# A change to a kernel

A Trainium2 kernel in Tile. Each change is traced through the code before it is run; then its result is given, and at the end why.

## The inputs

From the reference program:

~~~python
D_MODEL = 1024
BATCH = 1
SEQ = 1024
DEPTH = 2
CTX_LEN = 256
GRID_W = 64
N_MIXERS = 4
MLP_HIDDEN = 4 * D_MODEL
N_MOD = 6
NORM_EPS = 1e-6
NEG_INF = -1e30
ATTN_HEADS = 16
ATTN_KV_HEADS = 4
ATTN_GROUP = ATTN_HEADS // ATTN_KV_HEADS
HEAD_DIM = D_MODEL // ATTN_HEADS
WINDOW = 128
ATTN_BLOCK = 128
ROPE_BASE = 10000.0
ROPE_AXIS_DIM = HEAD_DIM // 2
ROPE_FREQS = ROPE_AXIS_DIM // 2
GLA_HEADS = 4
GLA_KEY_DIM = D_MODEL // 2
GLA_VAL_DIM = D_MODEL
GLA_DK = GLA_KEY_DIM // GLA_HEADS
GLA_DV = GLA_VAL_DIM // GLA_HEADS
GLA_GATE_RANK = 16
GLA_TAU = 16.0
SCAN_CHUNK = 64
RWKV_HEAD_SIZE = 64
RWKV_HEADS = D_MODEL // RWKV_HEAD_SIZE
RWKV_DECAY_RANK = 64
RWKV_AAA_RANK = 64
RWKV_GATE_RANK = 128
RWKV_LN_EPS = 64e-5
L2_EPS = 1e-12
HGRN_EXPAND = 128
HGRN_HEADS = D_MODEL // HGRN_EXPAND
HGRN_FORGET_DIM = HGRN_HEADS * HGRN_EXPAND
HGRN_IN_DIM = D_MODEL // HGRN_HEADS
N_ATTN_LAYERS = (DEPTH + 3) // N_MIXERS
N_GLA_LAYERS = (DEPTH + 2) // N_MIXERS
~~~

The reference program's inputs, by name, type and shape:

~~~text
x: float32 [1, 1024, 1024]
c: float32 [1, 1024]
ctx: float32 [1, 256, 1024]
c_ctx: float32 [1024]
w_mod: float32 [2, 1024, 6144]
b_mod: float32 [2, 6144]
g_pre_mix: float32 [2, 1024]
g_post_mix: float32 [2, 1024]
g_pre_mlp: float32 [2, 1024]
g_post_mlp: float32 [2, 1024]
w_mlp_in: float32 [2, 1024, 4096]
w_mlp_out: float32 [2, 4096, 1024]
attn_w_qkv: float32 [1, 1024, 1536]
attn_w_o: float32 [1, 1024, 1024]
attn_sink: float32 [1, 16]
gla_w_in: float32 [1, 1024, 3072]
gla_w_gate_down: float32 [1, 2, 1024, 16]
gla_w_gate_up: float32 [1, 2, 16, 512]
gla_gate_bias: float32 [1, 2, 512]
gla_g_norm: float32 [1, 256]
gla_w_o: float32 [1, 1024, 1024]
rwkv_mix: float32 [0, 6, 1024]
rwkv_w_rkv: float32 [0, 3, 1024, 1024]
rwkv_w0: float32 [0, 2, 1024]
rwkv_w_down: float32 [0, 2, 1024, 64]
rwkv_w_up: float32 [0, 2, 64, 1024]
rwkv_a0: float32 [0, 2, 1024]
rwkv_a_down: float32 [0, 2, 1024, 64]
rwkv_a_up: float32 [0, 2, 64, 1024]
rwkv_g_down: float32 [0, 1024, 128]
rwkv_g_up: float32 [0, 128, 1024]
rwkv_k_k: float32 [0, 1024]
rwkv_k_a: float32 [0, 1024]
rwkv_r_k: float32 [0, 16, 64]
rwkv_ln_w: float32 [0, 1024]
rwkv_ln_b: float32 [0, 1024]
rwkv_w_o: float32 [0, 1024, 1024]
hgrn_w_in: float32 [0, 1024, 3072]
hgrn_w_f: float32 [0, 2, 1024, 1024]
hgrn_lb: float32 [2, 1024]
hgrn_g_norm: float32 [0, 128]
hgrn_w_o: float32 [0, 1024, 1024]
~~~

## The kernel

This version passes the check below. Parts that the changes do not touch are left out, as marked.

~~~python
import math
from contextlib import ExitStack
import numpy as np
import concourse.bass as bass
import concourse.tile as tile
from concourse import mybir
from concourse.masks import make_identity
F32 = mybir.dt.float32
F32R = mybir.dt.float32r
AF = mybir.ActivationFunctionType
ALU = mybir.AluOpType
PSUM = bass.MemoryType.PSUM
DRAM = bass.MemoryType.DRAM
P = 128
D = 1024
KT = D // P
SEQ = 1024
CTX = 256
NC_T = CTX // P
NL_T = SEQ // P
NT = NC_T + NL_T
HID = 4096
HEADS = 16
KVH = 4
HD = 64
GRID_W = 64
EPS = 1e-6
BIG = 1e30
GH = 4
DK = 128
DV = 256
RANK = 16
TAU = 16.0
SLOTS = 46
class Acts:
    def __init__(self, kb, groups):
        self.kb, self.groups = kb, groups
        self.at = {i: (g, n) for g, grp in enumerate(groups) for n, i in enumerate(grp)}
        self.slots = [None] * len(groups)
    def alloc(self, g):
        if self.slots[g] is None:
            w = P * len(self.groups[g])
            per = 1024 // w
            self.slots[g] = [
                [self.kb.u((P, per, w), F32R, f"a{part}") for _ in range(KT // per)] for part in "hl"
            ]
        return self.slots[g]
    def pieces(self, i):
        g, n = self.at[i]
        sl = self.alloc(g)
        per = KT // len(sl[0])
        ts = slice(P * n, P * (n + 1))
        return [(per * j, per * (j + 1), sl[0][j][:, :, ts], sl[1][j][:, :, ts]) for j in range(len(sl[0]))]
    def group(self, g, k):
        sl = self.slots[g]
        per = KT // len(sl[0])
        return tuple(sl[part][k // per][:, k % per, :] for part in range(2))
    def tile(self, i, k):
        g, n = self.at[i]
        return tuple(a[:, P * n : P * (n + 1)] for a in self.group(g, k))
class Backbone:
    def __init__(self, es, tc, t, out):
        self.tc, self.nc, self.t, self.out = tc, tc.nc, t, out
        self.n = 0
        self.cp = es.enter_context(tc.tile_pool(name="cp", bufs=1))
        self.sm = es.enter_context(tc.tile_pool(name="sm", bufs=4))
        self.up = es.enter_context(tc.tile_pool(name="up", bufs=SLOTS))
        self.hp = es.enter_context(tc.tile_pool(name="hp", bufs=4))
        self.pp = es.enter_context(tc.tile_pool(name="pp", bufs=1, space=PSUM))
        self.dp = es.enter_context(tc.tile_pool(name="dp", bufs=1, space=DRAM))
    def nm(self, s):
        self.n += 1
        return f"{s}_{self.n}"
    def u(self, shape=(P, 1024), dt=F32, s="u"):
        free = int(np.prod(shape[1:]))
        tl = self.up.tile([P, 1024], dt, tag="u", name=self.nm(s))
        if len(shape) == 3:
            return tl[:, :free].rearrange("p (a b) -> p a b", a=shape[1])
        return tl[:, :free]
    def half(self, s="h", dt=F32):
        return self.hp.tile([P, 512], dt, tag="half", name=self.nm(s))
    def small(self, w, s="sm"):
        return self.sm.tile([P, w], F32, tag=f"s{w}", name=self.nm(s), bufs=8)
    def const(self, shape, s, dt=F32, tag=None):
        return self.cp.tile(list(shape), dt, tag=tag or s, name=s)
    def ps2(self, s="s"):
        return self.pp.tile([P, 1024], F32, tag="s", name=self.nm(s), bufs=2)
    def ps1(self, s="b"):
        return self.pp.tile([P, 512], F32, tag="b", name=self.nm(s), bufs=4)
    def split(self, src, hi, lo):
        self.nc.scalar.copy(hi, src)
        self.nc.vector.tensor_tensor(lo, src, hi.bitcast(F32), op=ALU.subtract)
    def weight(self, srcs, s="w"):
        raw = self.u(s=s + "r")
        for sl, ap in srcs:
            dst = raw[sl] if not callable(sl) else sl(raw)
            self.nc.sync.dma_start(dst, ap)
        hi, lo = self.u(dt=F32R, s=s + "h"), self.u(dt=F32R, s=s + "l")
        self.split(raw, hi, lo)
        return hi, lo
    def mm3(self, out, a, b, start, stop):
        mm = self.nc.tensor.matmul
        mm(out, a[0], b[0], start=start, stop=False)
        mm(out, a[0], b[1], start=False, stop=False)
        mm(out, a[1], b[0], start=False, stop=stop)
    def rstd(self, ss, w, inv_n):
        nc = self.nc
        r = self.small(w, "rs")
        nc.gpsimd.tensor_scalar(r, ss, inv_n, EPS, ALU.mult, ALU.add)
        nc.gpsimd.tensor_tensor(r, r, self.mhalf[:, :w], op=ALU.pow)
        return r
    def consts(self):
        nc, t = self.nc, self.t
        self.ident = self.const([P, P], "ident")
        make_identity(nc, self.ident)
        self.mhalf = self.const([P, 4], "mhalf")
        nc.gpsimd.memset(self.mhalf, -0.5)
        rows = self.half("rows")[:40, :P]
        nc.sync.dma_start(rows[0:16, :], t["g_pre_mix"].rearrange("l (k p) -> (l k) p", p=P))
        nc.sync.dma_start(rows[16:32, :], t["g_pre_mlp"].rearrange("l (k p) -> (l k) p", p=P))
        nc.sync.dma_start(rows[32:40, :], t["gla_gate_bias"].rearrange("o d (k p) -> (o d k) p", p=P))
        crow = self.half("crow")[:16, :P]
        nc.sync.dma_start(crow[0:8, :], t["c"].rearrange("o (k p) -> (o k) p", p=P))
        nc.sync.dma_start(crow[8:16, :], t["c_ctx"].rearrange("(k p) -> k p", p=P))
        nc.scalar.activation(crow, crow, AF.Silu)
        pc = self.ps1()
        nc.tensor.transpose(pc[:, 0:16], crow, self.ident[:16, :16])
        nc.tensor.transpose(pc[:, 16:56], rows, self.ident[:40, :40])
        self.cT = self.const([P, KT, 32], "cT")
        nc.gpsimd.memset(self.cT, 0.0)
        nc.vector.tensor_copy(self.cT[:, :, 0:2], pc[:, 0:16].rearrange("p (s k) -> p k s", s=2))
        self.cols = self.const([P, 40], "cols")
        nc.vector.tensor_copy(self.cols, pc[:, 16:56])
    def mod_start(self, l, g):
        nc, t = self.nc, self.t
        st = {"l": l, "g": g, "k": 0, "ps": self.ps1("mod")}
        return st
    def mod_step(self, st):
        nc = self.nc
        k, g, l = st["k"], st["g"], st["l"]
        wm = []
        for h in range(2):
            raw = self.u(s="wm")
            c0 = 2048 * g + 1024 * h
            nc.sync.dma_start(raw, self.t["w_mod"][l, P * k : P * (k + 1), c0 : c0 + 1024])
            wm.append(raw)
        for j in range(4):
            nc.tensor.matmul(
                st["ps"][32 * j : 32 * (j + 1), :],
                self.cT[:, k, :],
                wm[j // 2][:, 512 * (j % 2) : 512 * (j % 2 + 1)],
                start=(k == 0),
                stop=(k == KT - 1),
                tile_position=(0, 32 * j),
            )
        st["k"] += 1
        if st["k"] == KT:
            self.mod_end(st)
    def mod_end(self, st):
        nc, t = self.nc, self.t
        l, g = st["l"], st["g"]
        rows = self.half("brow")
# ... lines 163 to 168 left out
        nc.vector.tensor_add(m, st["ps"], rows)
# ... lines 170 to 189 left out
    def modcols(self, l, which, shift, scale):
        nc = self.nc
        G = self.const([P, 2, KT], f"G{l}{which}")
        S = self.const([P, 2, KT], f"S{l}{which}")
# ... lines 194 to 199 left out
        return G, S
    def gate_rows(self, l, which, s):
        nc = self.nc
        gm = self.gm[l, 1 + which]
        row = self.u(s="grow")
        for j in range(2):
            r = 32 * (2 * which + j) + s
            pb = self.ps1("grow")
            nc.tensor.matmul(pb, self.ident[:, r : r + 1].to_broadcast([P, P]), gm, start=True, stop=True)
            nc.scalar.copy(row[:, 512 * j : 512 * (j + 1)], pb)
        return row
    def pre_norm(self, x, l, which, s, dst):
        nc = self.nc
        G, S = self.pre[l, which]
        xn = self.u(s="xn")
        ss = self.small(1, "ss")
        nc.scalar.activation(xn, x, AF.Square, accum_out=ss)
        r = self.rstd(ss, 1, 1.0 / D)
        nc.vector.tensor_scalar(xn, x, r, None, ALU.mult)
        h = self.u((P, KT, P), s="h")
        for q in range(2):
            pt = self.ps1("xt")
            for k in range(4):
                kk = 4 * q + k
                nc.tensor.transpose(pt[:, P * k : P * (k + 1)], xn[:, P * kk : P * (kk + 1)], self.ident)
            for k in range(4):
                kk = 4 * q + k
                src = pt[:, P * k : P * (k + 1)]
                sc, sh = G[:, s, kk : kk + 1], S[:, s, kk : kk + 1]
                if k % 2 == 0:
                    nc.scalar.activation(h[:, kk, :], src, AF.Identity, scale=sc, bias=sh)
                else:
                    nc.vector.tensor_scalar(h[:, kk, :], src, sc, sh, ALU.mult, ALU.add)
        for k0, k1, hi, lo in dst:
            self.split(h[:, k0:k1, :], hi, lo)
    def post_norm(self, y, x, grow):
        nc = self.nc
        o = self.u(s="xo")
        ss = self.small(1, "ss")
        nc.scalar.activation(o, y, AF.Square, accum_out=ss)
        r = self.rstd(ss, 1, 1.0 / D)
        nc.vector.scalar_tensor_tensor(o, y, r, grow, ALU.mult, ALU.mult)
        nc.gpsimd.tensor_tensor(o, o, x, op=ALU.add)
        return o
    def x_in(self, i):
        t = self.t
        x = self.u(s="x")
        src = t["ctx"][0, P * i : P * (i + 1), :] if i < NC_T else t["x"][0, P * (i - NC_T) : P * (i - NC_T + 1), :]
        self.nc.sync.dma_start(x, src)
        return x
    def attn_consts(self):
        nc, t = self.nc, self.t
        self.rope = self.const([P, 2, NL_T, 32], "rope")
# ... lines 253 to 255 left out
        self.nsink = self.const([P, HEADS], "nsink")
        nc.vector.tensor_scalar(self.nsink, sk, -1.0, None, ALU.mult)
        self.mask = self.const([P, 768], "mask")
# ... lines 259 to 269 left out
        q, kv = [], []
# ... lines 271 to 278 left out
    def qkv_tile(self, i, h, wq, wkv):
        nc = self.nc
        pq, pkv = self.ps2("q"), self.ps1("kv")
        for k in range(KT):
            a = h.tile(i, k)
            for n in range(2):
                sl = slice(512 * n, 512 * (n + 1))
                self.mm3(pq[:, sl], a, (wq[k][0][:, sl], wq[k][1][:, sl]), k == 0, k == KT - 1)
            self.mm3(pkv, a, wkv[k], k == 0, k == KT - 1)
        q = self.u(s="q")
        for p in range(2):
            nc.scalar.activation(
                q[:, 512 * p : 512 * (p + 1)].rearrange("p (i b d) -> p i b d", i=4, b=2),
                pq[:, 512 * p : 512 * (p + 1)].rearrange("p (b i d) -> p i b d", b=2, i=4),
                AF.Copy,
                scale=-(HD**-0.5),
            )
        kv = self.half("k")
        nc.scalar.copy(kv, pkv)
        v = self.v[i // 4][:, i % 4, :]
        nc.gpsimd.tensor_copy(v, kv[:, 256:512])
        k_ = kv[:, 0:256]
        if i >= NC_T:
            q, k_ = self.rotate(q, 16, i - NC_T), self.rotate(k_, 4, i - NC_T)
        qT = self.u((P, 8, P), s="qT")
        for g in range(2):
            pt = self.ps1("qt")
            for c in range(4):
                cc = 4 * g + c
                nc.tensor.transpose(pt[:, P * c : P * (c + 1)], q[:, P * cc : P * (cc + 1)], self.ident)
            dst = qT[:, 4 * g : 4 * (g + 1), :]
            src = pt.rearrange("p (a b) -> p a b", a=4)
            if g == 0:
                nc.vector.tensor_copy(dst, src)
            else:
                nc.scalar.copy(dst, src)
        self.qT[i] = qT
        pt = self.ps1("kt")
        for p in range(2):
            nc.tensor.transpose(pt[:, P * p : P * (p + 1)], k_[:, P * p : P * (p + 1)], self.ident)
        for p in range(2):
            nc.vector.tensor_copy(self.kslice(p, i, 1), pt[:, P * p : P * (p + 1)])
    def kslice(self, p, i, n):
        if i < NC_T:
            return self.kTc[:, p, P * i : P * (i + n)]
        return self.kTl[p][:, P * (i - NC_T) : P * (i - NC_T + n)]
    def rotate(self, x, nh, b):
        nc = self.nc
        o = self.u(s="rot") if nh == 16 else self.half("rk")[:, :256]
        w = 32 * nh
        t1 = self.half("t1")[:, :w]
        t2 = self.half("t2")[:, :w]
        def half(ap, i):
            v = ap.rearrange("p (g two f) -> p g two f", two=2, f=16)[:, :, i, :]
            return v.rearrange("p (h a) f -> p h a f", a=2)
        def tab(c):
            v = self.rope[:, c, b, :].rearrange("p (a f) -> p a f", a=2)
            return v.unsqueeze(1).to_broadcast([P, nh, 2, 16])
        def tmp(tt):
            return tt.rearrange("p (h a f) -> p h a f", a=2, f=16)
        x1, x2 = half(x, 0), half(x, 1)
        nc.vector.tensor_tensor(tmp(t1), x1, tab(0), op=ALU.mult)
        nc.vector.tensor_tensor(tmp(t2), x2, tab(1), op=ALU.mult)
        nc.vector.tensor_tensor(half(o, 0), tmp(t1), tmp(t2), op=ALU.subtract)
        t3 = self.half("t3")[:, :w]
        t4 = self.half("t4")[:, :w]
        nc.gpsimd.tensor_tensor(tmp(t3), x2, tab(0), op=ALU.mult)
        nc.gpsimd.tensor_tensor(tmp(t4), x1, tab(1), op=ALU.mult)
        nc.gpsimd.tensor_tensor(half(o, 1), tmp(t3), tmp(t4), op=ALU.add)
        return o
    def attend(self, i):
        nc = self.nc
        qT = self.qT[i]
        lat = i >= NC_T
        b = i - NC_T
        k0, k1 = (max(b - 1, 0), min(b + 2, NL_T)) if lat else (0, 0)
        nloc = P * (k1 - k0)
        off = 512 - nloc
        w = nloc + CTX
        if not lat:
            mask = self.mask[:, 384:640]
        elif b == NL_T - 1:
            mask = self.mask.rearrange("p (a k) -> p a k", a=2)[:, :, 0:256]
        else:
            mask = self.mask[:, 384 - nloc : 640]
        ktiles = [NC_T + k for k in range(k0, k1)] + list(range(NC_T))
        oT = self.u((P, 8, P), s="oT")
        for p in range(2):
            probs = [[None] * 4 for _ in range(2)]
            nm, sums = self.small(8, "nm"), self.small(8, "sum")
            for i4 in range(4):
                ps = [self.ps2("sc") for _ in range(2)]
                for part in range(2):
                    for e in range(2):
                        m = (part + e) % 2
                        rows = slice(64 * e, 64 * (e + 1))
                        om = slice(64 * m, 64 * (m + 1))
                        lhsT = qT[rows, 4 * p + i4, om]
                        if lat:
                            nc.tensor.matmul(
                                ps[e][om, off:512], lhsT, self.kTl[p][rows, P * k0 : P * k1], start=True, stop=True
                            )
                    for e in range(2):
                        m = (part + e) % 2
                        rows = slice(64 * e, 64 * (e + 1))
                        om = slice(64 * m, 64 * (m + 1))
                        lhsT = qT[rows, 4 * p + i4, om]
                        nc.tensor.matmul(ps[e][om, 512:768], lhsT, self.kTc[rows, p, :], start=True, stop=True)
                for e in range(2):
                    head = (2 * p + e) * 4 + i4
                    c = 4 * e + i4
                    pr = self.u(s="pr")[:, :w]
                    def like(ap):
                        return ap if len(mask.shape) == 2 else ap.rearrange("p (a k) -> p a k", a=2)
                    nc.vector.tensor_tensor_reduce(
                        out=like(pr), in0=like(ps[e][:, off:768]), in1=mask, scale=1.0,
                        scalar=self.nsink[:, head : head + 1],
                        op0=ALU.add, op1=ALU.min, accum_out=nm[:, c : c + 1],
                    )
                    nc.scalar.activation(
                        pr, pr, AF.Exp, bias=nm[:, c : c + 1], scale=-1.0, accum_out=sums[:, c : c + 1]
                    )
                    probs[e][i4] = pr
            den = self.small(8, "den")
            nc.vector.tensor_sub(den, nm, self.nsink[:, 8 * p : 8 * (p + 1)])
            nc.scalar.activation(den, den, AF.Exp)
            nc.vector.tensor_add(den, den, sums)
            nc.vector.reciprocal(den, den)
            for e in range(2):
                for i4 in range(4):
                    c = 4 * e + i4
                    pr = probs[e][i4]
                    nc.gpsimd.tensor_scalar(pr, pr, den[:, c : c + 1], None, ALU.mult)
            po = self.ps1("o")
            nk = len(ktiles)
            for kt, tile_i in enumerate(ktiles):
                pT = self.u((P, 2, 512), s="pT")
                for e in range(2):
                    pt = self.ps1("pt")
                    for i4 in range(4):
                        nc.tensor.transpose(
                            pt[:, P * i4 : P * (i4 + 1)], probs[e][i4][:, P * kt : P * (kt + 1)], self.ident
                        )
                    if e == 0:
                        nc.vector.tensor_copy(pT[:, e, :], pt)
                    else:
                        nc.scalar.copy(pT[:, e, :], pt)
                for e in range(2):
                    g = 2 * p + e
                    nc.tensor.matmul(
                        po[64 * e : 64 * (e + 1), :],
                        self.v[tile_i // 4][:, tile_i % 4, HD * g : HD * (g + 1)],
                        pT[:, e, :],
                        start=(kt == 0),
                        stop=(kt == nk - 1),
                    )
            nc.scalar.copy(oT[:, 4 * p : 4 * (p + 1), :], po.rearrange("p (a b) -> p a b", a=4))
        self.oT[i] = oT
    def o_weights_attn(self):
        w = self.t["attn_w_o"][0].rearrange("(p b i d) n -> p i b d n", p=2, b=2, i=4)
        res = []
        for p in range(2):
            for i4 in range(4):
                srcs = [(slice(64 * e, 64 * (e + 1)), w[p, i4, e]) for e in range(2)]
                res.append(self.weight(srcs, "wo"))
        return res
    def out_proj(self, o, wo):
        py = self.ps2("y")
        for n in range(2):
            sl = slice(512 * n, 512 * (n + 1))
            for k in range(KT):
                self.mm3(py[:, sl], (o[0][:, k, :], o[1][:, k, :]), (wo[k][0][:, sl], wo[k][1][:, sl]), k == 0, k == KT - 1)
        return py
# ... lines 452 to 456 left out
        def load_in(n):
            c0 = P * n
            src = w_in[:, c0 : c0 + P].rearrange("(k p) n -> p k n", p=P)
            return self.weight([(lambda r: r.rearrange("p (k n) -> p k n", k=KT), src)], "wi")
        def load_out(n):
            return self.weight([(slice(None), w_out[P * n : P * (n + 1), :])], "wu")
        acc = {}
        nxt = load_in(0)
# ... lines 465 to 504 left out
    def gla_consts(self):
# ... lines 506 to 515 left out
        self.after = self.const([P, P], "after", mybir.dt.int32)
# ... lines 517 to 523 left out
        self.fac = [self.const([P, 2, NT], f"fac{h}") for h in range(GH)]
        self.ogd = [self.dp.tile([P, D], F32, name=f"ogd{i}") for i in range(NL_T)]
# ... lines 526 to 535 left out
    def gla_head_weights(self, c0):
        src = self.t["gla_w_in"][0][:, c0 : c0 + P].rearrange("(k p) n -> p k n", p=P)
        hi, lo = self.weight([(lambda r: r.rearrange("p (k n) -> p k n", k=KT), src)], "wh")
        return [(hi[:, P * k : P * (k + 1)], lo[:, P * k : P * (k + 1)]) for k in range(KT)]
    def rows_proj(self, h, i, w):
        pv = self.ps1("rp")
        for k in range(KT):
            self.mm3(pv, h.tile(i, k), w[k], k == 0, k == KT - 1)
        return pv
    def gla_v(self, h, i, w, hp):
        if i % 2 == 0:
            self.gv[hp, i // 2] = self.u((P, 2, 512), s="gv")
        self.nc.scalar.copy(self.gv[hp, i // 2][:, i % 2, :], self.rows_proj(h, i, w))
    def gla_og(self, h, i, w, n):
        nc = self.nc
        og = self.half("og")
        nc.scalar.activation(og, self.rows_proj(h, i, w), AF.Silu)
        og3 = og.rearrange("p (a v) -> p a v", a=2)
        nc.gpsimd.tensor_tensor(og3, og3, self.gnorm.unsqueeze(1).to_broadcast([P, 2, DV]), op=ALU.mult)
        nc.sync.dma_start(self.ogd[i - NC_T][:, 512 * n : 512 * (n + 1)], og)
    def gla_down(self, h):
        nc, t = self.nc, self.t
        raw = self.u((P, KT, P), s="gd")
        nc.gpsimd.memset(raw, 0.0)
        for d in range(2):
            src = t["gla_w_gate_down"][0, d].rearrange("(k p) r -> p k r", p=P)
            for o in (0, 32):
                nc.sync.dma_start(raw[:, :, o + RANK * d : o + RANK * (d + 1)], src)
# ... lines 564 to 587 left out
    def chunks(g):
        return slice(0, 2) if g == 0 else slice(4 * g - 2, 4 * g + 2)
    def gla_gates(self, head, g):
        nc = self.nc
        w = CTX if g == 0 else 512
# ... lines 593 to 626 left out
        return res
    def gla_head(self, h, head, wk, wq):
        nc = self.nc
        if head % 2 == 0:
# ... lines 631 to 654 left out
        mid, tot, fac = self.mid[head], self.tot[head], self.fac[head]
# ... lines 656 to 663 left out
        nc.scalar.activation(fac, fac, AF.Exp, scale=1.0 / TAU)
    def kchunk(self, head, d, i):
        if i < NC_T:
            return self.gkc[head // 2][:, 2 * (head % 2) + d, P * i : P * (i + 1)]
        return self.lat_chunk(self.gk[head], d, i)
    @staticmethod
    def lat_chunk(pair, d, i):
        g, n = divmod(i - NC_T, 4)
        return pair[g][:, d, P * n : P * (n + 1)]
    def gla_update(self, hp, d, i):
        nc = self.nc
        pt = self.ps1("kT")
        for e in range(2):
            nc.tensor.transpose(pt[:, P * e : P * (e + 1)], self.kchunk(2 * hp + e, d, i), self.ident)
        kt = self.half("kt")[:, : 2 * P]
        nc.scalar.copy(kt, pt[:, : 2 * P])
        pu = self.ps1("U")
        v = self.gv[hp, i // 2][:, i % 2, :]
        for e in range(2):
            sl = slice(DV * e, DV * (e + 1))
            nc.tensor.matmul(pu[:, sl], kt[:, P * e : P * (e + 1)], v[:, sl], start=True, stop=True)
        return pu
    def gla_step(self, hp, d, prev, i, q, r):
        for e in range(2):
            sl = slice(DV * e, DV * (e + 1))
            fac = self.fac[2 * hp + e][:, d, prev : prev + 1]
            self.nc.gpsimd.tensor_scalar(r[:, sl], q[:, sl], fac, None, ALU.mult)
    def gla_add(self, hp, d, i, r):
        pu = self.gla_update(hp, d, i)
        q = self.half("Q")
        if r is None:
            self.nc.vector.tensor_copy(q, pu)
        else:
            self.nc.vector.tensor_add(q, r, pu)
        return q
    def gla_backward(self, hp):
        order = list(reversed(range(NC_T))) + list(reversed(range(NC_T, NT)))
        states, q = {}, None
        for n, i in enumerate(order):
            r = None
            if n:
                if i < NC_T:
                    r = self.half("Rb")
                else:
                    if (i - NC_T) % 2 == 1:
                        pair = self.u((P, 2, 512), s="Rb")
                    r = pair[:, (i - NC_T) % 2, :]
                    states[i] = r
                self.gla_step(hp, 1, order[n - 1], i, q, r)
            if n < NT - 1:
                q = self.gla_add(hp, 1, i, r)
        return states
    def gla_forward(self, hp, back, done):
        nc = self.nc
        q = None
        for i in range(NT):
            r = None
            if i:
                r = self.half("Rf")
                self.gla_step(hp, 0, i - 1, i, q, r)
            if i >= NC_T:
                pa = self.ps1("A")
                pa4 = pa.rearrange("p (e d t) -> p e d t", e=2, d=2)
                for e in range(2):
                    head = 2 * hp + e
                    for d in range(2):
                        nc.tensor.matmul(
                            pa4[:, e, d, :], self.kchunk(head, d, i), self.lat_chunk(self.gq[head], d, i), start=True, stop=True
                        )
                am = self.half("Am")[:, : 2 * P].rearrange("p (e t) -> p e t", e=2)
                nc.vector.tensor_tensor(
                    am, pa4[:, :, 1, :], self.twice.unsqueeze(1).to_broadcast([P, 2, P]), op=ALU.mult
                )
                nc.vector.copy_predicated(
                    am, self.after.unsqueeze(1).to_broadcast([P, 2, P]), pa4[:, :, 0, :]
                )
                po = self.ps1("oo")
                v = self.gv[hp, i // 2][:, i % 2, :]
                for e in range(2):
                    head = 2 * hp + e
                    sl = slice(DV * e, DV * (e + 1))
                    nc.tensor.matmul(po[:, sl], self.lat_chunk(self.gq[head], 1, i), back[i][:, sl], start=True, stop=False)
                    nc.tensor.matmul(po[:, sl], am[:, e, :], v[:, sl], start=False, stop=False)
                    nc.tensor.matmul(po[:, sl], self.lat_chunk(self.gq[head], 0, i), r[:, sl], start=False, stop=True)
                done(i, po)
            if i < NT - 1:
                q = self.gla_add(hp, 0, i, r)
    def gla_out(self, i, o0, o1):
        nc = self.nc
        sg = self.u(s="sg")
        nc.sync.dma_start(sg, self.ogd[i - NC_T])
        on = self.u(s="on")
        ss = self.small(4, "ss4")
        for hd in range(GH):
            src = (o0, o1)[hd // 2][:, DV * (hd % 2) : DV * (hd % 2 + 1)]
            sl = slice(DV * hd, DV * (hd + 1))
            nc.scalar.activation(on[:, sl], src, AF.Square, accum_out=ss[:, hd : hd + 1])
        r = self.rstd(ss, 4, 1.0 / DV)
        for hd in range(GH):
            src = (o0, o1)[hd // 2][:, DV * (hd % 2) : DV * (hd % 2 + 1)]
            sl = slice(DV * hd, DV * (hd + 1))
            nc.vector.scalar_tensor_tensor(on[:, sl], src, r[:, hd : hd + 1], sg[:, sl], ALU.mult, ALU.mult)
        hi, lo = self.u((P, KT, P), F32R, "oh"), self.u((P, KT, P), F32R, "ol")
        for g in range(2):
            pt = self.ps1("oT")
            for k in range(4):
                kk = 4 * g + k
                nc.tensor.transpose(pt[:, P * k : P * (k + 1)], on[:, P * kk : P * (kk + 1)], self.ident)
            sl = slice(4 * g, 4 * (g + 1))
            self.split(pt.rearrange("p (a b) -> p a b", a=4), hi[:, sl, :], lo[:, sl, :])
        return hi, lo
    def stream(self, i):
        return 1 if i < NC_T else 0
    def run(self):
        nc, t = self.nc, self.t
        self.mt, self.gm, self.pre = {}, {}, {}
        self.qT, self.oT = {}, {}
        self.consts()
        st = self.mod_start(0, 0)
        for _ in range(KT):
# ... lines 784 to 786 left out
        self.attn_consts()
        xs = [self.x_in(0), self.x_in(1)]
        wq, wkv = self.qkv_weights()
        self.kTc = self.u((P, 2, CTX), s="kTc")
        self.kTl = [self.u(s="kTl") for _ in range(2)]
        self.v = [self.u((P, 4, 256), s="v") for _ in range(3)]
        st = self.mod_start(0, 1)
        for i in range(NT):
            x = xs.pop(0)
            h = Acts(self, [[i]])
            self.pre_norm(x, 0, 0, self.stream(i), h.pieces(i))
            if i + 2 < NT:
                xs.append(self.x_in(i + 2))
            self.qkv_tile(i, h, wq, wkv)
            if i >= 2:
                self.mod_step(st)
        st = self.mod_start(0, 2)
        for i in range(NT):
            self.attend(i)
            if i < KT:
                self.mod_step(st)
        wo = self.o_weights_attn()
        rows = [self.gate_rows(0, 0, s) for s in range(2)]
        x1d = [self.dp.tile([P, D], F32, name=f"x1d{i}") for i in range(NT)]
        h1 = Acts(self, groups)
        for i in range(NT):
            x = self.x_in(i)
            hi, lo = self.u((P, KT, P), F32R, "oh"), self.u((P, KT, P), F32R, "ol")
            self.split(self.oT[i], hi, lo)
            y = self.out_proj((hi, lo), wo)
            x1 = self.post_norm(y, x, rows[self.stream(i)])
            nc.sync.dma_start(x1d[i], x1)
            self.pre_norm(x1, 0, 1, self.stream(i), h1.pieces(i))
        mods = []
        def mod_next():
            if not mods or mods[-1]["k"] == KT:
                mods.append(self.mod_start(1, len(mods)))
            self.mod_step(mods[-1])
        first = {}
        def gla_first():
            first["rows"] = [self.gate_rows(0, 1, s) for s in range(2)]
            first["wv"] = self.gla_col_weights(1024)
        hooks = [[mod_next] * (2 if b < 9 else 1) for b in range(15)] + [[gla_first]]
        x2d = [self.dp.tile([P, D], F32, name=f"x2d{i}") for i in range(NL_T)]
# ... lines 831 to 841 left out
        lat = range(NC_T, NT)
# ... lines 843 to 847 left out
        o0 = {}
        def keep(i, po):
            if (i - NC_T) % 2 == 0:
                o0["pair"] = self.u((P, 2, 512), s="o0")
            o0[i] = o0["pair"][:, (i - NC_T) % 2, :]
            nc.scalar.copy(o0[i], po)
        for head in range(2):
            self.gla_head(h2, head, self.gla_head_weights(P * 4 + P * head), self.gla_head_weights(P * head))
        back = self.gla_backward(0)
        self.gla_forward(0, back, keep)
        wv = self.gla_col_weights(1536)
        for i in range(NT):
            self.gla_v(h2, i, wv, 1)
        for head in range(2, 4):
            self.gla_head(h2, head, self.gla_head_weights(P * 4 + P * head), self.gla_head_weights(P * head))
        back = self.gla_backward(1)
        w = t["gla_w_o"][0]
        wo = [self.weight([(slice(None), w[P * k : P * (k + 1), :])], "wo") for k in range(KT)]
        row = self.gate_rows(1, 0, 0)
        x3d = [self.dp.tile([P, D], F32, name=f"x3d{i}") for i in range(NL_T)]
        h3 = Acts(self, lat_groups)
        def close(i, po):
            oT = self.gla_out(i, o0[i], po)
            y = self.out_proj(oT, wo)
            x = self.u(s="x2")
            nc.sync.dma_start(x, x2d[i - NC_T])
            x3 = self.post_norm(y, x, row)
            nc.sync.dma_start(x3d[i - NC_T], x3)
            self.pre_norm(x3, 1, 1, 0, h3.pieces(i))
        self.gla_forward(1, back, close)
        last = {}
        def last_rows():
            last["row"] = self.gate_rows(1, 1, 0)
        def finish1(i, y):
            x = self.u(s="x3")
            nc.sync.dma_start(x, x3d[i - NC_T])
            x4 = self.post_norm(y, x, last["row"])
            nc.sync.dma_start(self.out[0, P * (i - NC_T) : P * (i - NC_T + 1), :], x4)
        self.mlp(1, h3, [[] for _ in range(15)] + [[last_rows]], finish1)
def backbone(tc, t, out):
    with ExitStack() as es:
        Backbone(es, tc, t, out).run()
def rope_tables():
    f = np.arange(16, dtype=np.float32)
    inv = np.float32(10000.0) ** (-f * np.float32(2.0) / np.float32(32.0))
    pos = np.arange(SEQ)
    row, col = (pos // GRID_W).astype(np.float32), (pos % GRID_W).astype(np.float32)
    ang = np.concatenate([row[:, None] * inv, col[:, None] * inv], axis=1).astype(np.float32)
    return np.stack([np.cos(ang), np.sin(ang)]).astype(np.float32)
_INS = [
# ... lines 898 to 901 left out
def kernel(**inputs):
# ... lines 903 to 907 left out
    t = {
        n[3:]: nc.dram_tensor(n, a.shape, mybir.dt.from_np(a.dtype), kind="ExternalInput").ap()
        for n, a in arrays.items()
    }
    out = nc.dram_tensor("out_0", (1, SEQ, D), F32, kind="ExternalOutput").ap()
# ... lines 913 to 917 left out
~~~

## The check

Each version is built for the chip and then run in the instruction-level simulator with its race detector on. The run must end, and the outputs must be finite and agree with the reference within bounds. A version can fail by a data race, a semaphore race, a deadlock, NaN or inf, wrong values, a read of memory that it has not written, or a refusal by the build. The simulator fills memory that was never written with NaN and refuses most reads of bytes that still belong to an earlier tile. Tile gives a tile its slot at its first write; tiles of one tag take their slots in the order in which the code first writes them, while other ready work may be reordered; a deadlock over slots is found when the kernel is built. The race detector takes semaphore waits and drains, with what follows from them, as order. Queue order serves between TensorE's matmuls and transposes, except in the row-tile case below; on another engine it does not order a compute instruction's write after an earlier compute instruction's read, whatever the distance. It also counts as data races, when nothing orders them, two engines on one PSUM bank and 32-partition quadrant, reads included; two matmuls from different row tiles of one tiling mode into one bank and quadrant; and two Pool instructions in which different Q7 cores both read or both write the same 16 partitions, the cores being counted from each operand's start partition. A wait on an engine's compute instruction covers its earlier compute instructions. Most reads of SBUF or PSUM bytes last written under another tensor's name are refused, padding included.

## Change 1, to the kernel above

~~~diff
--- before.py
+++ after.py
@@ -31,7 +31,7 @@
 DV = 256
 RANK = 16
 TAU = 16.0
-SLOTS = 46
+SLOTS = 45
 class Acts:
     def __init__(self, kb, groups):
         self.kb, self.groups = kb, groups
@@ -65,7 +65,7 @@
         self.cp = es.enter_context(tc.tile_pool(name="cp", bufs=1))
         self.sm = es.enter_context(tc.tile_pool(name="sm", bufs=4))
         self.up = es.enter_context(tc.tile_pool(name="up", bufs=SLOTS))
-        self.hp = es.enter_context(tc.tile_pool(name="hp", bufs=4))
+        self.hp = es.enter_context(tc.tile_pool(name="hp", bufs=6))
         self.pp = es.enter_context(tc.tile_pool(name="pp", bufs=1, space=PSUM))
         self.dp = es.enter_context(tc.tile_pool(name="dp", bufs=1, space=DRAM))
     def nm(self, s):
@@ -122,7 +122,12 @@
         crow = self.half("crow")[:16, :P]
         nc.sync.dma_start(crow[0:8, :], t["c"].rearrange("o (k p) -> (o k) p", p=P))
         nc.sync.dma_start(crow[8:16, :], t["c_ctx"].rearrange("(k p) -> k p", p=P))
-        nc.scalar.activation(crow, crow, AF.Silu)
+        nc.scalar.preload_act_table_set("natural_log_exp_and_others")
+        sg = self.half("sg")[:16, :P]
+        nc.scalar.activation(sg, crow, AF.Exp, scale=-1.0)
+        nc.vector.tensor_scalar(sg, sg, 1.0, None, ALU.add)
+        nc.vector.reciprocal(sg, sg)
+        nc.vector.tensor_mul(crow, crow, sg)
         pc = self.ps1()
         nc.tensor.transpose(pc[:, 0:16], crow, self.ident[:16, :16])
         nc.tensor.transpose(pc[:, 16:56], rows, self.ident[:40, :40])
@@ -208,30 +213,33 @@
             nc.tensor.matmul(pb, self.ident[:, r : r + 1].to_broadcast([P, P]), gm, start=True, stop=True)
             nc.scalar.copy(row[:, 512 * j : 512 * (j + 1)], pb)
         return row
-    def pre_norm(self, x, l, which, s, dst):
+    def pre_norm(self, x, l, which, s, dst, inplace=False):
         nc = self.nc
         G, S = self.pre[l, which]
-        xn = self.u(s="xn")
+        xn = x if inplace else self.u(s="xn")
         ss = self.small(1, "ss")
-        nc.scalar.activation(xn, x, AF.Square, accum_out=ss)
+        junk = dst[0][2] if inplace else xn.rearrange("p (a b) -> p a b", a=KT)
+        nc.scalar.activation(junk, x.rearrange("p (a b) -> p a b", a=KT), AF.Square, accum_out=ss)
         r = self.rstd(ss, 1, 1.0 / D)
         nc.vector.tensor_scalar(xn, x, r, None, ALU.mult)
-        h = self.u((P, KT, P), s="h")
         for q in range(2):
             pt = self.ps1("xt")
             for k in range(4):
                 kk = 4 * q + k
                 nc.tensor.transpose(pt[:, P * k : P * (k + 1)], xn[:, P * kk : P * (kk + 1)], self.ident)
+            h = self.half("h").rearrange("p (k t) -> p k t", k=4)
             for k in range(4):
                 kk = 4 * q + k
                 src = pt[:, P * k : P * (k + 1)]
                 sc, sh = G[:, s, kk : kk + 1], S[:, s, kk : kk + 1]
                 if k % 2 == 0:
-                    nc.scalar.activation(h[:, kk, :], src, AF.Identity, scale=sc, bias=sh)
+                    nc.scalar.activation(h[:, k, :], src, AF.Identity, scale=sc, bias=sh)
                 else:
-                    nc.vector.tensor_scalar(h[:, kk, :], src, sc, sh, ALU.mult, ALU.add)
-        for k0, k1, hi, lo in dst:
-            self.split(h[:, k0:k1, :], hi, lo)
+                    nc.vector.tensor_scalar(h[:, k, :], src, sc, sh, ALU.mult, ALU.add)
+            for k0, k1, hi, lo in dst:
+                a, b = max(k0, 4 * q), min(k1, 4 * q + 4)
+                if a < b:
+                    self.split(h[:, a - 4 * q : b - 4 * q, :], hi[:, a - k0 : b - k0, :], lo[:, a - k0 : b - k0, :])
     def post_norm(self, y, x, grow):
         nc = self.nc
         o = self.u(s="xo")
@@ -293,13 +301,12 @@
                 AF.Copy,
                 scale=-(HD**-0.5),
             )
-        kv = self.half("k")
-        nc.scalar.copy(kv, pkv)
-        v = self.v[i // 4][:, i % 4, :]
-        nc.gpsimd.tensor_copy(v, kv[:, 256:512])
-        k_ = kv[:, 0:256]
+        k_ = self.half("k")[:, 0:256]
+        nc.scalar.copy(k_, pkv[:, 0:256])
+        nc.scalar.copy(self.v[i // 4][:, i % 4, :], pkv[:, 256:512])
         if i >= NC_T:
-            q, k_ = self.rotate(q, 16, i - NC_T), self.rotate(k_, 4, i - NC_T)
+            self.rotate(q, 16, i - NC_T)
+            self.rotate(k_, 4, i - NC_T)
         qT = self.u((P, 8, P), s="qT")
         for g in range(2):
             pt = self.ps1("qt")
@@ -324,10 +331,7 @@
         return self.kTl[p][:, P * (i - NC_T) : P * (i - NC_T + n)]
     def rotate(self, x, nh, b):
         nc = self.nc
-        o = self.u(s="rot") if nh == 16 else self.half("rk")[:, :256]
         w = 32 * nh
-        t1 = self.half("t1")[:, :w]
-        t2 = self.half("t2")[:, :w]
         def half(ap, i):
             v = ap.rearrange("p (g two f) -> p g two f", two=2, f=16)[:, :, i, :]
             return v.rearrange("p (h a) f -> p h a f", a=2)
@@ -337,103 +341,128 @@
         def tmp(tt):
             return tt.rearrange("p (h a f) -> p h a f", a=2, f=16)
         x1, x2 = half(x, 0), half(x, 1)
+        t3 = self.half("t3")[:, :w]
+        nc.gpsimd.tensor_tensor(tmp(t3), x1, tab(1), op=ALU.mult)
+        t1, t2 = self.half("t1")[:, :w], self.half("t2")[:, :w]
         nc.vector.tensor_tensor(tmp(t1), x1, tab(0), op=ALU.mult)
         nc.vector.tensor_tensor(tmp(t2), x2, tab(1), op=ALU.mult)
-        nc.vector.tensor_tensor(half(o, 0), tmp(t1), tmp(t2), op=ALU.subtract)
-        t3 = self.half("t3")[:, :w]
-        t4 = self.half("t4")[:, :w]
-        nc.gpsimd.tensor_tensor(tmp(t3), x2, tab(0), op=ALU.mult)
-        nc.gpsimd.tensor_tensor(tmp(t4), x1, tab(1), op=ALU.mult)
-        nc.gpsimd.tensor_tensor(half(o, 1), tmp(t3), tmp(t4), op=ALU.add)
-        return o
-    def attend(self, i):
-        nc = self.nc
-        qT = self.qT[i]
-        lat = i >= NC_T
+        nc.gpsimd.tensor_tensor(x2, x2, tab(0), op=ALU.mult)
+        nc.vector.tensor_tensor(x1, tmp(t1), tmp(t2), op=ALU.subtract)
+        nc.gpsimd.tensor_tensor(x2, x2, tmp(t3), op=ALU.add)
+    def block(self, i):
+        if i < NC_T:
+            return 0, 0, CTX, self.mask[:, 384:640], list(range(NC_T))
         b = i - NC_T
-        k0, k1 = (max(b - 1, 0), min(b + 2, NL_T)) if lat else (0, 0)
+        k0, k1 = max(b - 1, 0), min(b + 2, NL_T)
         nloc = P * (k1 - k0)
-        off = 512 - nloc
-        w = nloc + CTX
-        if not lat:
-            mask = self.mask[:, 384:640]
-        elif b == NL_T - 1:
+        if b == NL_T - 1:
             mask = self.mask.rearrange("p (a k) -> p a k", a=2)[:, :, 0:256]
         else:
             mask = self.mask[:, 384 - nloc : 640]
-        ktiles = [NC_T + k for k in range(k0, k1)] + list(range(NC_T))
-        oT = self.u((P, 8, P), s="oT")
-        for p in range(2):
-            probs = [[None] * 4 for _ in range(2)]
-            nm, sums = self.small(8, "nm"), self.small(8, "sum")
+        return k0, k1, nloc + CTX, mask, [NC_T + k for k in range(k0, k1)] + list(range(NC_T))
+    def scores(self, st, i4):
+        nc = self.nc
+        i, p = st["i"], st["p"]
+        qT = self.qT[i]
+        k0, k1, w, mask, _ = self.block(i)
+        off = 768 - w
+        ps = [self.ps2("sc") for _ in range(2)]
+        for lat in (True, False):
+            if lat and k0 == k1:
+                continue
+            for part in range(2):
+                for e in range(2):
+                    m = (part + e) % 2
+                    rows = slice(64 * e, 64 * (e + 1))
+                    om = slice(64 * m, 64 * (m + 1))
+                    lhsT = qT[rows, 4 * p + i4, om]
+                    if lat:
+                        nc.tensor.matmul(
+                            ps[e][om, off:512], lhsT, self.kTl[p][rows, P * k0 : P * k1], start=True, stop=True
+                        )
+                    else:
+                        nc.tensor.matmul(ps[e][om, 512:768], lhsT, self.kTc[rows, p, :], start=True, stop=True)
+        def like(ap):
+            return ap if len(mask.shape) == 2 else ap.rearrange("p (a k) -> p a k", a=2)
+        for e in range(2):
+            head = (2 * p + e) * 4 + i4
+            c = 4 * e + i4
+            pr = self.u(s="pr")[:, :w]
+            nc.vector.tensor_tensor_reduce(
+                out=like(pr), in0=like(ps[e][:, off:768]), in1=mask, scale=1.0,
+                scalar=self.nsink[:, head : head + 1],
+                op0=ALU.add, op1=ALU.min, accum_out=st["nm"][:, c : c + 1],
+            )
+            nc.scalar.activation(
+                pr, pr, AF.Exp, bias=st["nm"][:, c : c + 1], scale=-1.0, accum_out=st["sums"][:, c : c + 1]
+            )
+            st["probs"][e][i4] = pr
+    def softmax(self, st):
+        nc = self.nc
+        p, nm = st["p"], st["nm"]
+        den = self.small(8, "den")
+        nc.vector.tensor_sub(den, nm, self.nsink[:, 8 * p : 8 * (p + 1)])
+        nc.scalar.activation(den, den, AF.Exp)
+        nc.vector.tensor_add(den, den, st["sums"])
+        nc.vector.reciprocal(den, den)
+        for i4 in range(4):
+            for e in range(2):
+                c = 4 * e + i4
+                pr = st["probs"][e][i4]
+                nc.gpsimd.tensor_scalar(pr, pr, den[:, c : c + 1], 0.0, ALU.mult, ALU.add)
+    def values(self, st, kt):
+        nc = self.nc
+        i, p = st["i"], st["p"]
+        ktiles = self.block(i)[4]
+        if kt >= len(ktiles):
+            return
+        if kt == 0:
+            st["po"] = self.ps1("o")
+        po, tile_i = st["po"], ktiles[kt]
+        pT = self.u((P, 2, 512), s="pT")
+        for e in range(2):
+            pt = self.ps1("pt")
             for i4 in range(4):
-                ps = [self.ps2("sc") for _ in range(2)]
-                for part in range(2):
-                    for e in range(2):
-                        m = (part + e) % 2
-                        rows = slice(64 * e, 64 * (e + 1))
-                        om = slice(64 * m, 64 * (m + 1))
-                        lhsT = qT[rows, 4 * p + i4, om]
-                        if lat:
-                            nc.tensor.matmul(
-                                ps[e][om, off:512], lhsT, self.kTl[p][rows, P * k0 : P * k1], start=True, stop=True
-                            )
-                    for e in range(2):
-                        m = (part + e) % 2
-                        rows = slice(64 * e, 64 * (e + 1))
-                        om = slice(64 * m, 64 * (m + 1))
-                        lhsT = qT[rows, 4 * p + i4, om]
-                        nc.tensor.matmul(ps[e][om, 512:768], lhsT, self.kTc[rows, p, :], start=True, stop=True)
-                for e in range(2):
-                    head = (2 * p + e) * 4 + i4
-                    c = 4 * e + i4
-                    pr = self.u(s="pr")[:, :w]
-                    def like(ap):
-                        return ap if len(mask.shape) == 2 else ap.rearrange("p (a k) -> p a k", a=2)
-                    nc.vector.tensor_tensor_reduce(
-                        out=like(pr), in0=like(ps[e][:, off:768]), in1=mask, scale=1.0,
-                        scalar=self.nsink[:, head : head + 1],
-                        op0=ALU.add, op1=ALU.min, accum_out=nm[:, c : c + 1],
-                    )
-                    nc.scalar.activation(
-                        pr, pr, AF.Exp, bias=nm[:, c : c + 1], scale=-1.0, accum_out=sums[:, c : c + 1]
-                    )
-                    probs[e][i4] = pr
-            den = self.small(8, "den")
-            nc.vector.tensor_sub(den, nm, self.nsink[:, 8 * p : 8 * (p + 1)])
-            nc.scalar.activation(den, den, AF.Exp)
-            nc.vector.tensor_add(den, den, sums)
-            nc.vector.reciprocal(den, den)
-            for e in range(2):
+                nc.tensor.transpose(
+                    pt[:, P * i4 : P * (i4 + 1)], st["probs"][e][i4][:, P * kt : P * (kt + 1)], self.ident
+                )
+            if e == 0:
+                nc.vector.tensor_copy(pT[:, e, :], pt)
+            else:
+                nc.scalar.copy(pT[:, e, :], pt)
+        for e in range(2):
+            g = 2 * p + e
+            nc.tensor.matmul(
+                po[64 * e : 64 * (e + 1), :],
+                self.v[tile_i // 4][:, tile_i % 4, HD * g : HD * (g + 1)],
+                pT[:, e, :],
+                start=(kt == 0),
+                stop=(kt == len(ktiles) - 1),
+            )
+        if kt == len(ktiles) - 1:
+            if p == 0:
+                self.oT[i] = self.u((P, 8, P), s="oT")
+            nc.scalar.copy(self.oT[i][:, 4 * p : 4 * (p + 1), :], po.rearrange("p (a b) -> p a b", a=4))
+    def attention(self, steps):
+        before = None
+        for i in range(NT):
+            for p in range(2):
+                st = {
+                    "i": i, "p": p, "probs": [[None] * 4 for _ in range(2)],
+                    "nm": self.small(8, "nm"), "sums": self.small(8, "sum"),
+                }
                 for i4 in range(4):
-                    c = 4 * e + i4
-                    pr = probs[e][i4]
-                    nc.gpsimd.tensor_scalar(pr, pr, den[:, c : c + 1], None, ALU.mult)
-            po = self.ps1("o")
-            nk = len(ktiles)
-            for kt, tile_i in enumerate(ktiles):
-                pT = self.u((P, 2, 512), s="pT")
-                for e in range(2):
-                    pt = self.ps1("pt")
-                    for i4 in range(4):
-                        nc.tensor.transpose(
-                            pt[:, P * i4 : P * (i4 + 1)], probs[e][i4][:, P * kt : P * (kt + 1)], self.ident
-                        )
-                    if e == 0:
-                        nc.vector.tensor_copy(pT[:, e, :], pt)
-                    else:
-                        nc.scalar.copy(pT[:, e, :], pt)
-                for e in range(2):
-                    g = 2 * p + e
-                    nc.tensor.matmul(
-                        po[64 * e : 64 * (e + 1), :],
-                        self.v[tile_i // 4][:, tile_i % 4, HD * g : HD * (g + 1)],
-                        pT[:, e, :],
-                        start=(kt == 0),
-                        stop=(kt == nk - 1),
-                    )
-            nc.scalar.copy(oT[:, 4 * p : 4 * (p + 1), :], po.rearrange("p (a b) -> p a b", a=4))
-        self.oT[i] = oT
+                    self.scores(st, i4)
+                    if before:
+                        self.values(before, i4)
+                if before:
+                    self.values(before, 4)
+                self.softmax(st)
+                before = st
+            if steps:
+                steps.pop(0)()
+        for kt in range(5):
+            self.values(before, kt)
     def o_weights_attn(self):
         w = self.t["attn_w_o"][0].rearrange("(p b i d) n -> p i b d n", p=2, b=2, i=4)
         res = []
@@ -548,8 +577,11 @@
         self.nc.scalar.copy(self.gv[hp, i // 2][:, i % 2, :], self.rows_proj(h, i, w))
     def gla_og(self, h, i, w, n):
         nc = self.nc
-        og = self.half("og")
-        nc.scalar.activation(og, self.rows_proj(h, i, w), AF.Silu)
+        og, px = self.half("og"), self.rows_proj(h, i, w)
+        nc.scalar.activation(og, px, AF.Exp, scale=-1.0)
+        nc.gpsimd.tensor_scalar(og, og, 1.0, 1.0, ALU.mult, ALU.add)
+        nc.vector.reciprocal(og, og)
+        nc.vector.tensor_tensor(og, og, px, op=ALU.mult)
         og3 = og.rearrange("p (a v) -> p a v", a=2)
         nc.gpsimd.tensor_tensor(og3, og3, self.gnorm.unsqueeze(1).to_broadcast([P, 2, DV]), op=ALU.mult)
         nc.sync.dma_start(self.ogd[i - NC_T][:, 512 * n : 512 * (n + 1)], og)
@@ -687,7 +719,7 @@
         for e in range(2):
             sl = slice(DV * e, DV * (e + 1))
             fac = self.fac[2 * hp + e][:, d, prev : prev + 1]
-            self.nc.gpsimd.tensor_scalar(r[:, sl], q[:, sl], fac, None, ALU.mult)
+            self.nc.gpsimd.tensor_scalar(r[:, sl], q[:, sl], fac, 0.0, ALU.mult, ALU.add)
     def gla_add(self, hp, d, i, r):
         pu = self.gla_update(hp, d, i)
         q = self.half("Q")
@@ -763,12 +795,14 @@
             src = (o0, o1)[hd // 2][:, DV * (hd % 2) : DV * (hd % 2 + 1)]
             sl = slice(DV * hd, DV * (hd + 1))
             nc.vector.scalar_tensor_tensor(on[:, sl], src, r[:, hd : hd + 1], sg[:, sl], ALU.mult, ALU.mult)
+        return on
+    def turn(self, on):
         hi, lo = self.u((P, KT, P), F32R, "oh"), self.u((P, KT, P), F32R, "ol")
         for g in range(2):
             pt = self.ps1("oT")
             for k in range(4):
                 kk = 4 * g + k
-                nc.tensor.transpose(pt[:, P * k : P * (k + 1)], on[:, P * kk : P * (kk + 1)], self.ident)
+                self.nc.tensor.transpose(pt[:, P * k : P * (k + 1)], on[:, P * kk : P * (kk + 1)], self.ident)
             sl = slice(4 * g, 4 * (g + 1))
             self.split(pt.rearrange("p (a b) -> p a b", a=4), hi[:, sl, :], lo[:, sl, :])
         return hi, lo
@@ -791,32 +825,41 @@
         self.kTl = [self.u(s="kTl") for _ in range(2)]
         self.v = [self.u((P, 4, 256), s="v") for _ in range(3)]
         st = self.mod_start(0, 1)
-        for i in range(NT):
-            x = xs.pop(0)
+        def pre(i):
             h = Acts(self, [[i]])
-            self.pre_norm(x, 0, 0, self.stream(i), h.pieces(i))
+            self.pre_norm(xs.pop(0), 0, 0, self.stream(i), h.pieces(i), inplace=True)
             if i + 2 < NT:
                 xs.append(self.x_in(i + 2))
+            return h
+        h = pre(0)
+        for i in range(NT):
+            nxt = pre(i + 1) if i + 1 < NT else None
             self.qkv_tile(i, h, wq, wkv)
+            h = nxt
             if i >= 2:
                 self.mod_step(st)
         st = self.mod_start(0, 2)
-        for i in range(NT):
-            self.attend(i)
-            if i < KT:
-                self.mod_step(st)
+        self.attention([lambda: self.mod_step(st)] * KT)
         wo = self.o_weights_attn()
         rows = [self.gate_rows(0, 0, s) for s in range(2)]
         x1d = [self.dp.tile([P, D], F32, name=f"x1d{i}") for i in range(NT)]
         h1 = Acts(self, groups)
-        for i in range(NT):
-            x = self.x_in(i)
+        def mixed(i, o, nxt, wo, x, row, xd, h, l):
+            n = nxt()
+            y = self.out_proj(o, wo)
+            x1 = self.post_norm(y, x, row)
+            nc.sync.dma_start(xd, x1)
+            self.pre_norm(x1, l, 1, self.stream(i), h.pieces(i))
+            return n
+        def parts(i):
+            if i >= NT:
+                return None
             hi, lo = self.u((P, KT, P), F32R, "oh"), self.u((P, KT, P), F32R, "ol")
             self.split(self.oT[i], hi, lo)
-            y = self.out_proj((hi, lo), wo)
-            x1 = self.post_norm(y, x, rows[self.stream(i)])
-            nc.sync.dma_start(x1d[i], x1)
-            self.pre_norm(x1, 0, 1, self.stream(i), h1.pieces(i))
+            return hi, lo
+        o = parts(0)
+        for i in range(NT):
+            o = mixed(i, o, lambda: parts(i + 1), wo, self.x_in(i), rows[self.stream(i)], x1d[i], h1, 0)
         mods = []
         def mod_next():
             if not mods or mods[-1]["k"] == KT:
@@ -861,20 +904,20 @@
         for head in range(2, 4):
             self.gla_head(h2, head, self.gla_head_weights(P * 4 + P * head), self.gla_head_weights(P * head))
         back = self.gla_backward(1)
+        on = {}
+        def close(i, po):
+            on[i] = self.gla_out(i, o0[i], po)
+        self.gla_forward(1, back, close)
         w = t["gla_w_o"][0]
         wo = [self.weight([(slice(None), w[P * k : P * (k + 1), :])], "wo") for k in range(KT)]
         row = self.gate_rows(1, 0, 0)
         x3d = [self.dp.tile([P, D], F32, name=f"x3d{i}") for i in range(NL_T)]
         h3 = Acts(self, lat_groups)
-        def close(i, po):
-            oT = self.gla_out(i, o0[i], po)
-            y = self.out_proj(oT, wo)
+        o = self.turn(on[NC_T])
+        for i in lat:
             x = self.u(s="x2")
             nc.sync.dma_start(x, x2d[i - NC_T])
-            x3 = self.post_norm(y, x, row)
-            nc.sync.dma_start(x3d[i - NC_T], x3)
-            self.pre_norm(x3, 1, 1, 0, h3.pieces(i))
-        self.gla_forward(1, back, close)
+            o = mixed(i, o, lambda: self.turn(on[i + 1]) if i + 1 < NT else None, wo, x, row, x3d[i - NC_T], h3, 1)
         last = {}
         def last_rows():
             last["row"] = self.gate_rows(1, 1, 0)
~~~

### Trace

1. Hunks, in order.
- `SLOTS` 46 to 45; `hp` bufs 4 to 6. One 4096 B slot leaves tag "u" and two 2048 B slots join tag "half".
- `consts`: Silu becomes Exp, add, reciprocal, multiply; a table preload; new half tile `sg`.
- `pre_norm`: `inplace`, `junk = dst[0][2]`, `h` becomes a half tile per `q`.
- `qkv_tile`: `k_` and `v` copied from `pkv` by ScalarE; rotation in place.
- `rotate`: three half temporaries, results into `x`.
- `attend` split into `block`, `scores`, `softmax`, `values`, `attention`; tags "s", "b", "u", "s8".
- `gla_og`: Silu by Exp, reading `px` in PSUM.
- `gla_step`: adds 0.0.
- `gla_out` returns `on`; new `turn`.
- `run`: `pre` one tile ahead, `mixed`, `parts`, and the out projection moved after `gla_forward`.

2. SBUF total. Per partition 45 × 4096 + 6 × 2048 = 196608 B, and before 46 × 4096 + 4 × 2048 = 196608 B. The sum is unchanged.

3. Silu forms. `1/(1+exp(-x))` times `x` is Silu. Exp overflows only below about x = -88. In `gla_og` GpSimd touches only `og` and `gnorm`, both in SBUF, and VectorE reads one PSUM input, `px`. ScalarE's read of `px` precedes VectorE's through the `og` chain. Whether the builder has `preload_act_table_set` the Trainium skill does not say.

4. `pre_norm` in place. For `Acts(self, [[i]])`, w = 128 and per = 8, so `dst[0][2]` is the hi tile, shape [128, 8, 128], dtype F32R. Square writes it, `accum_out` goes to fp32 `ss`, and `split` overwrites k 0:4 then 4:8. `split` already writes F32R from ScalarE with `scalar.copy`; an activation with accumulator into F32R is a new form whose acceptance the printed lines do not decide. `tensor_scalar(xn, x, r...)` depends on `r`, which follows the Square read, so the overwrite of `x` is ordered. For w = 512 groups, per = 2: q = 1 gives (a, b) = (4, 6) and (6, 8), `h[:, 0:2]`, `h[:, 2:4]`, `hi[:, 0:2]`. Indices agree. The non-inplace junk view needs `xn` 2-D with 1024 columns, which `u` gives.

5. `rotate`. t3 = x1·sin, t1 = x1·cos, t2 = x2·sin, then x2 = x2·cos, x1 = t1 − t2, x2 += t3. This equals the old pair x1cos − x2sin and x2cos + x1sin. The overwrite of x2 follows the read for t2 and that of x1 follows the read for t3, both tracked by Tile on one tile. Pool operands all start at partition 0, so each core keeps its 16 partitions. Live half tiles: `k_`, t1 to t3, plus `h`: within 6.

6. Is tag "u" enough in the QKV loop? `wq` is 8 pairs, 16 slots; `wkv` shape is left out, at 8 to 16 slots. kTc 1, kTl 2, v 3, qT up to 10. At i = 8, `pre(9)` holds h8 (2), h9 (2), x9 (1); qT holds 8. With wkv at 8: 16 + 8 + 6 + 8 + 5 = 43, x9 then frees; q, qT8 bring 44; h8 frees before `wm` (2). With 16 the old code would need 16 + 16 + 6 + 9 + q and more, over 46, so wkv is packed near 8. At i = 7: 24 + 6 + qT 7 + h7, h8 4 + x8 = 42; x9 is loaded after x8's last use, 42; q and qT7 give 44 at most. It fits by about one slot, given the unseen `qkv_weights`.

7. Attention slots. qT and oT together about 11, k/v 6, probs of `before` 8 and of `st` 8, pT 1, wm 2: 36 of 45. Tag "b" (4): `mod` state, `po`, and two for `pt`; `po` of `before` ends at `values(before, 4)` before the next is written. Tag "s8" (8): nm, sums, den for two states, 6. Context tiles have 2 ktiles, edge tiles 4, middle tiles 5; kt 0 to 4 covers all. `oT[i]` is made at p = 0 and its second half written at p = 1, before `parts` reads it. `steps` holds 8 calls, popped at i = 0 to 7.

8. Score matmuls and PSUM banks. `ps[e]` spans two banks: columns off:512 in the first, 512:768 in the second; off = 768 − w = 512 − nloc as before. Row tile e always writes `ps[e]`, so each row tile keeps its own PSUM tile; the two writes into one bank use `om` halves 0:64 and 64:128 from the same rows. Each is start and stop alone. The cross-row-tile rule is met by `ps = [self.ps2("sc") for _ in range(2)]`. A slot reuse may pass a bank to the other row tile, but only after VectorE's read, which waits on the matmuls. In `values` both matmuls use all 128 rows and disjoint quadrants of `po`; the interleaved score groups lie in other banks, so the written-bits of `po` stay.

9. First `mixed` loop: is tag "u" enough? Fixed: `wo` 16, `rows` 2. `h1` takes 2 slots per token tile, allocated per group (`groups` left out; `gla_gates` suggests 2, 4, 4): 4, then 12 at i = 2, then 20 at i = 6. Order at trip i: x_i written, `parts(i+1)`, out_proj, post_norm, pre_norm.
- i = 2: at `parts(3)`: 18 + h1 4 + oT3..9 7 + x + o2 2 + o3 2 = 34. At the splits: 18 + 12 + oT4..9 6 + o3 2 + xn, xo = 40.
- i = 6: at `parts(7)`: 18 + 12 + 3 + 1 + 4 = 38. At the splits: 18 + 20 + oT8, oT9 2 + o7 2 = 42; xn lives until the q = 1 transposes and xo until its DMA: 44, and q = 0 needs only half of the new group.
- i = 7: 38 + oT8, oT9 2 + o7 2 + x 1 + o8 2 = 45. The hi/lo of o8 are slots 44 and 45; oT8 then frees (44), out_proj frees o7 (42), xo, xn follow. xn6 and xo6 release by earlier work. It fits exactly.
- i = 8: 38 + oT9 + o8 2 + x + o9 2 = 44.
The count holds provided no other "u" tile lives; `mt` and `gm` come from left-out `mod_end` lines.

10. Second `mixed` loop. During `gla_forward(1)` the `on` tiles gather (8) while `wo` (16) is no longer held, a net saving. Afterwards: wo 16, row 1, h3 8 then 16. At the first trip: 17 + on 7 + x + 4 = 29. At the sixth: 33 + on 2 + 2 + 1 + 2 = 40. The lambdas are called inside the same trip, so `i` is current. `x2d` is written in left-out lines before these reads.

11. Removed waits. The Pool copy of `v` goes; `v` and `k_` are now two ScalarE reads of one bank, same engine, after the `pkv` group stops.

12. Weighing. No certain fault was found. The riskiest place is tag "u" at i = 7 of the first `mixed` loop, where the count reaches 45 of 45; it closes because `self.split(self.oT[i], hi, lo)` frees oT8 at once and waits on nothing later. One unseen live tile would take the count past 45. Next is a refusal of the F32R `junk` write or the preload. The forecast is a pass with thin margin.

Verdict before the run: it passes the check (chance of passing: 57 in 100).

### Result

The version passed the check.

## Why change 1 passed

A near version deadlocked:

~~~text
DeadlockException: Deadlock detected!
Tile reset_5868 (needed by I-5869, InstMemset from kernel.py::539) is waiting for a slot of tag 'mask' of pool 'cp' (bufs=1); all of that tag's slots are held by mask_196.
Tile gnorm_5879 (needed by I-5880, InstDMACopy from kernel.py::552) is waiting for a slot of tag 'rope' of pool 'cp' (bufs=1); all of that tag's slots are held by rope_190.
Tile t4_129_704 (needed by I-706, InstTensorTensor from kernel.py::351) is waiting for a slot of tag 'half' of pool 'hp' (bufs=4); all of that tag's slots are held by k_125_696, t1_126_699, t2_127_700, t3_128_703.
[cut]
~~~

From that version to this one:

~~~diff
--- before.py
+++ after.py
@@ -32,5 +32,5 @@
 RANK = 16
 TAU = 16.0
-SLOTS = 46
+SLOTS = 45
 class Acts:
     def __init__(self, kb, groups):
@@ -66,5 +66,5 @@
         self.sm = es.enter_context(tc.tile_pool(name="sm", bufs=4))
         self.up = es.enter_context(tc.tile_pool(name="up", bufs=SLOTS))
-        self.hp = es.enter_context(tc.tile_pool(name="hp", bufs=4))
+        self.hp = es.enter_context(tc.tile_pool(name="hp", bufs=6))
         self.pp = es.enter_context(tc.tile_pool(name="pp", bufs=1, space=PSUM))
         self.dp = es.enter_context(tc.tile_pool(name="dp", bufs=1, space=DRAM))
@@ -333,6 +333,4 @@
         nc = self.nc
         w = 32 * nh
-        t1 = self.half("t1")[:, :w]
-        t2 = self.half("t2")[:, :w]
         def half(ap, i):
             v = ap.rearrange("p (g two f) -> p g two f", two=2, f=16)[:, :, i, :]
@@ -344,12 +342,12 @@
             return tt.rearrange("p (h a f) -> p h a f", a=2, f=16)
         x1, x2 = half(x, 0), half(x, 1)
+        t3 = self.half("t3")[:, :w]
+        nc.gpsimd.tensor_tensor(tmp(t3), x1, tab(1), op=ALU.mult)
+        t1, t2 = self.half("t1")[:, :w], self.half("t2")[:, :w]
         nc.vector.tensor_tensor(tmp(t1), x1, tab(0), op=ALU.mult)
         nc.vector.tensor_tensor(tmp(t2), x2, tab(1), op=ALU.mult)
-        t3 = self.half("t3")[:, :w]
-        t4 = self.half("t4")[:, :w]
-        nc.gpsimd.tensor_tensor(tmp(t3), x2, tab(0), op=ALU.mult)
-        nc.gpsimd.tensor_tensor(tmp(t4), x1, tab(1), op=ALU.mult)
+        nc.gpsimd.tensor_tensor(x2, x2, tab(0), op=ALU.mult)
         nc.vector.tensor_tensor(x1, tmp(t1), tmp(t2), op=ALU.subtract)
-        nc.gpsimd.tensor_tensor(x2, tmp(t3), tmp(t4), op=ALU.add)
+        nc.gpsimd.tensor_tensor(x2, x2, tmp(t3), op=ALU.add)
     def block(self, i):
         if i < NC_T:
~~~

The likeliest break was tag "half" in the in-place `rotate`. The rule: a tile keeps its slot until its last access, and an overwrite of `x1` waits for every earlier read of `x1`.

In the near version `k_` is written before `rotate(q, ...)` and is held until its later transposes. `t1`, `t2` and `t3` fill the other three of `bufs=4`, as the message lists: k_125_696, t1_126_699, t2_127_700, t3_128_703. `t4` (I-706, its only write, `tmp(t4), x1, tab(1)`) needs a fifth slot. `t1` and `t2` are freed only by the subtract into `x1`, which waits for that read of `x1`. `t3` is freed only by the add, which needs `t4`. The build found the cycle, so no program existed. The `mask` and `rope` waits likely follow from it; their lines are left out.

The original kernel also had four temporaries at `bufs=4`, but its subtract wrote the separate tile `o` and freed `t1` and `t2` without waiting for `t4`.

This version reads `x1` first into `t3` and scales in place with `nc.gpsimd.tensor_tensor(x2, x2, tab(0), op=ALU.mult)`. That leaves `k_` plus three temporaries, four tiles, against `bufs=6`. By count either edit alone would break the cycle (not run).

The trace in hindsight. Step 5 decided it: `k_` and three temporaries fit six slots. Step 12 ranked tag "u" riskiest, whereas the near version broke on tag "half".

Step 6 is false in "x9 is loaded after x8's last use": `pre(7)` loads x9 before `pre(8)` runs, so i = 7 holds 24 + 6 + 7 + 4 + 2 = 43, not 42. Its peak of 44 stands.

Steps 6, 9 and 10 rested on left-out lines (`qkv_weights`, `groups`, `lat_groups`, `mod_end`). The result settles that 45 slots suffice and that the build accepts the F32R `junk` write and the table preload; their behaviour on a chip is not run.

To carry over. When an operation that wrote a fresh tile is made in place, count the tiles of the temporaries' tag that must be live together, including the caller's. Check whether the instruction that frees a temporary now waits on a read that itself needs a new slot.
